# A change to a kernel

A Trainium2 kernel in raw Bass. Each change is traced through the code before it is run; then its result is given, and at the end why.

## The inputs

From the reference program:

~~~python
D_MODEL = 1024
BATCH = 1
SEQ = 256
DEPTH = 2
HEAD_DIM = 64
HEADS_PER_GROUP = 8
DILATION_GROUPS = ((128, 1), (512, 4), (2048, 16))
N_GROUPS = len(DILATION_GROUPS)
ATTN_WIDTH = N_GROUPS * HEADS_PER_GROUP * HEAD_DIM
ATTN_OUT_WIDTH = HEADS_PER_GROUP * HEAD_DIM
CONV_CH = D_MODEL
CONV_WIDTH = 31
D_FF = ((8 * D_MODEL // 3 + 255) // 256) * 256
IN_WIDTH = 3 * ATTN_WIDTH + 2 * CONV_CH + 2 * D_MODEL
ROPE_THETA = 10000.0
Q_BLOCK = 128
EPS = 1e-6
NEG = -1e30
RNN_WIDTH = 1024
RNN_BLOCKS = 16
RNN_CONV = 4
LRU_C = 8.0
NSA_HEADS = 16
NSA_KV_HEADS = 4
GQA_REP = NSA_HEADS // NSA_KV_HEADS
CMP_BLOCK = 32
CMP_STRIDE = 16
CMP_HIDDEN = 128
SLC_BLOCK = 64
SLC_TOPK = 4
WINDOW = 256
Q_CHUNK = 64
FORCE_BONUS = 1.0e4
ROPE_THETA_2 = 500000.0
ROPE_DIM = HEAD_DIM // 4
SC_WIDTH = D_MODEL
SC_CONV = 3
D_FF_2 = 2816
FFN_CONV = 3
NEG_2 = -1e30
AB_SPLITS = (RNN_WIDTH, RNN_WIDTH, NSA_HEADS * HEAD_DIM) + (NSA_KV_HEADS * HEAD_DIM,) * 6 + (3 * NSA_HEADS,)
def setup_inputs(seed=0):
    out = dict(first_inputs(seed))
    for name, value in second_inputs(seed + 1).items():
        if name != "x":
            out[name + "_2"] = value
    return out
def setup_inputs(seed=0):
    import zlib
    import numpy as np
    out = dict(_drawn_inputs(seed))
    spreads = {}
    factors = {'ffn1_norm': 2.679,
     'mix_norm': 3.199,
     'q_norm': 8.0,
     'k_norm': 8.0,
     'conv_ln_g': 2.694,
     'ffn2_norm': 3.201,
     'norm_ffn_post_2': 3.105,
     'lru_b_r_2': 8.0,
     'lru_b_i_2': 8.0,
     'cmp_pe_k_2': 45.493,
     'cmp_pe_v_2': 8.0,
     'sc_conv_b_2': 6.031,
     'ffn_conv_b_2': 3.492}
    for name, (base, spread) in spreads.items():
        noise = np.random.default_rng([zlib.crc32(name.encode()), seed]).standard_normal(out[name].shape)
        drawn = base * np.exp(spread * noise) if base else spread * noise
        out[name] = __import__('jax').numpy.asarray(drawn.astype(out[name].dtype))
    for name, factor in factors.items():
        out[name] = (out[name] * factor).astype(out[name].dtype)
    return out
~~~

## The kernel

This version passes the check below. Parts that the changes do not touch are left out, as marked.

~~~python
import math
from contextlib import ExitStack
import numpy as np
import concourse.bass as bass
from concourse import mybir
ALU = mybir.AluOpType
ACT = mybir.ActivationFunctionType
F32 = mybir.dt.float32
F32R = mybir.dt.float32r
X_AXIS = mybir.AxisListType.X
P = 128
D_MODEL = 1024
SEQ = 256
DEPTH = 2
KT = D_MODEL // P
TT = SEQ // P
D_FF = 2816
FT = D_FF // P
# ... lines 19 to 22 left out
QT = GROUPS * GT
# ... lines 24 to 36 left out
HALF_BLOCK = CMP_STRIDE // 2
# ... lines 38 to 49 left out
class Count:
    def __init__(self):
        self.count, self.now, self.per, self.before = {}, None, {}, {}
    def next(self, sem, k=1):
        self.count[sem.name] = n = self.count.get(sem.name, 0) + k
        return n if self.now is None else self.now * self.per[sem.name] + n
    def last(self, sem):
        return self.count[sem.name]
    def skip(self, sem, k):
        self.count[sem.name] = self.count.get(sem.name, 0) + k
    def turn(self, i, per):
        self.now, self.per = i, {sem.name: k for sem, k in per}
        self.before = {name: self.count.get(name, 0) for name in self.per}
# ... lines 63 to 68 left out
def vector_columns():
    at, n = {}, 0
    for l in range(DEPTH):
        for name, width in (("ffn1_norm", KT), ("mix_norm", KT), ("ffn2_norm", KT), ("final_norm", KT),
# ... lines 73 to 76 left out
                            ("ffn_post", KT), ("ffn_conv_w", FT * SHORT_TAPS), ("ffn_conv_b", FT)):
# ... lines 78 to 87 left out
for _name, _width in (("mean_all", P), ("one", 1), ("eps", 1), ("eps_sq", 1),
# ... lines 89 to 99 left out
def shape_tables():
# ... lines 101 to 103 left out
    t["mean_all"] = np.full((P, P), 1.0 / D_MODEL)
# ... lines 105 to 125 left out
    half = HD // 8
# ... lines 127 to 147 left out
    t["eps"] = np.full((P, 1), EPS)
    t["eps_sq"] = np.full((P, 1), EPS * EPS)
    return np.concatenate([t[n] for n in TABLES], 1).astype(np.float32)
def build(nc, x_in, weights, vecs_in, tables_in, bv_in, mod_in, out):
    with ExitStack() as ctx:
        def sb(name, *shape, dt=F32):
            return ctx.enter_context(nc.sbuf_tensor(name, [P, *shape], dt))
        def sem(name):
            return ctx.enter_context(nc.semaphore(name))
        x = sb("x", KT, SEQ)
        work = sb("work", KT, SEQ)
        work_row = work[:, :, :].rearrange("p k t -> p (k t)")
# ... lines 160 to 183 left out
        tiny = sb("tiny", 8, KT)
# ... lines 185 to 254 left out
        def half(b, k):
            return bank[b][:, k * SEQ:(k + 1) * SEQ]
        def two(ap):
            return ap.rearrange("p (a b) -> p a b", a=2)
        def tab(name):
            at, width = TABLES[name]
            return tabs[:, at:at + width]
        def vec(name, l, k=0, width=1):
            at = VEC[name, l] + k
            return vecs[:, at:at + width]
        def rows(ap, n):
            return ap[:, None, :].broadcast_to([P, n, ap.shape[-1]])
        def cols(ap, n):
            return ap[:, :, None].broadcast_to([P, ap.shape[1], n])
        def compression_operand(kind):
            name = ("pe_k", "pe_v")[kind]
            for t in range(2):
                at = t * (HALF_BLOCK + P)
                pe = vec(name, 0, t * HALF_BLOCK, HALF_BLOCK)
# ... lines 274 to 280 stand in the diff
        hi_ready = sem("weight_high_parts_ready")
        lo_ready = [sem(f"weight_low_part_ready{i}") for i in range(SPLIT)]
        w_used = sem("weight_tiles_used")
        pair_full = sem("pair_in_psum")
        pair_free = [sem(f"pair_bank_free{i}") for i in range(2)]
        dve_link = sem("dve_result_written")
# ... lines 287 to 292 stand in the diff
        h_ready = sem("normed_tile_ready")
        x_ready = sem("x_tiles_updated")
        y_pair = sem("mixer_output_pair_taken")
        y_down = sem("ffn_output_bank_taken")
        gate_ready = sem("activated_gate_ready")
        gate_copied = sem("gate_tile_copied")
        gate_convolved = sem("gate_tile_convolved")
        hid_ready = sem("hidden_tile_ready")
        down_full = sem("down_bank_full")
        v_bias_full = sem("v_bias_loaded")
        high_ready = sem("high_part_ready")
        h_high = sem("normed_tile_high_part_ready")
        hm_full = sem("head_mean_in_psum")
        hm_root = sem("head_root_ready")
# ... lines 307 to 376 left out
        cpt_ready = sem("compressed_probabilities_turned_ready")
        co_full = sem("compressed_output_in_psum")
        co_free = sem("compressed_output_taken")
        y2_ready = sem("nsa_rows_ready")
        yfm_full = sem("nsa_turned_in_psum")
        yfm_ready = sem("nsa_turned_ready")
        bgv_ready = sem("short_conv_gated")
        out_ready = sem("output_ready")
        out_done = sem("output_stored")
        block = ctx.enter_context(nc.Block())
        N_TILES = weights.shape[0]
        units = TT * GH
        nsa_units = TT * NSA_HEADS
        @block.sync
# ... lines 391 to 397 stand in the diff
                if n == SPLIT - 1:
                    sp.dma_start(vecs[:, KT:], vecs_in[:, KT:]).then_inc(vecs_loaded, 16)
                    sp.dma_start(tabs[:, NORM_TAB:], tables_in[:, NORM_TAB:]).then_inc(tabs_loaded, 16)
            whole = N_TILES // RAW
            with sp.Fori(1, whole) as i:
                for n in range(RAW):
                    sp.wait_ge(lo_ready[n % SPLIT], i * (RAW // SPLIT) + (n // SPLIT + 1 - RAW // SPLIT))
                    tile = weights[bass.ds(i * RAW + n, 1)].rearrange("a p w -> (a p) w")
                    sp.dma_start(w_raw[:, n, :], tile).then_inc(w_full[n], 16)
            for n in range(whole * RAW, N_TILES):
                sp.wait_ge(lo_ready[n % SPLIT], (n - RAW) // SPLIT + 1)
                sp.dma_start(w_raw[:, n % RAW, :], weights[n]).then_inc(w_full[n % RAW], 16)
            for k in range(0, KT, 2):
                sp.wait_ge(out_ready, w.next(out_ready))
                sp.dma_start(out[:, k:k + 2, :], x[:, k:k + 2, :]).then_inc(out_done, 16)
            sp.wait_ge(out_done, w.next(out_done, 16 * KT // 2))
# ... lines 414 to 434 left out
        def _(pe):
# ... lines 436 to 439 left out
            def mm(o, lhs, rhs, start=True, stop=True, sig=None, share=False):
                ins = pe.matmul(o, lhs, rhs, start=start, stop=stop, skip_group_check=share)
                if sig is not None:
                    ins.then_inc(sig, 1)
                elif state["release"]:
                    ins.then_inc(w_used, 1)
                    state["release"] = False
                return ins
# ... lines 448 to 455 left out
            def product(o, n, k, hi, lo, first, last, sig=None, share=False):
                at = slice(k * P, k * P + P)
                mm(o, w_hi[:, n, at], hi, first, False, share=share)
                mm(o, w_hi[:, n, at], lo, False, False, share=share)
                mm(o, w_lo[:, n, at], hi, False, last, sig, share)
            def pair_bank(frees="pair"):
                k = state["pair"] % 2
                if owed[k] is not None:
# ... lines 464 to 474 left out
            def column(o, each=None, sig=None, order=range(KT), hi=normed_hi, lo=normed_lo):
                n = slot()
                for k, kt in enumerate(order):
                    if each is not None:
# ... lines 479 to 482 left out
            def normed_pair(b):
                tiles = [slot(), slot()]
                for kt in range(KT):
                    pe.wait_ge(h_high, w.next(h_high))
                    at = slice(kt * P, kt * P + P)
                    for c, n in enumerate(tiles):
                        mm(half(b, c), w_hi[:, n, at], h_hi[:, kt, :], (c, kt) == (0, 0), False, share=True)
                        mm(half(b, c), w_lo[:, n, at], h_hi[:, kt, :], False, False, share=True)
                for c, n in enumerate(tiles):
                    for kt in range(KT):
                        if c == 0:
                            pe.wait_ge(h_ready, w.next(h_ready))
                        mm(half(b, c), w_hi[:, n, kt * P:kt * P + P], h_lo[:, kt, :], False, kt == KT - 1,
                           pair_full if c and kt == KT - 1 else None, share=True)
                    slot_done()
            def late_pair(b, each, early, hi, lo):
                tiles = [slot(), slot()]
                for kt in range(early):
                    pe.wait_ge(each, w.next(each))
                    for c, n in enumerate(tiles):
                        product(half(b, c), n, kt, hi(kt), lo(kt), (c, kt) == (0, 0), False, share=True)
                for c, n in enumerate(tiles):
                    for kt in range(early, KT):
                        if c == 0:
                            pe.wait_ge(each, w.next(each))
                        product(half(b, c), n, kt, hi(kt), lo(kt), False, kt == KT - 1,
                                pair_full if c and kt == KT - 1 else None, share=True)
                    slot_done()
            def column_pair(each=None, frees="pair", order=range(KT), between=None, hi=normed_hi, lo=normed_lo):
                b = pair_bank(frees)
                if each is h_ready:
                    normed_pair(b)
                    return
                column(half(b, 0), each, order=order, hi=hi, lo=lo)
                if between is not None:
                    between()
                column(half(b, 1), sig=pair_full, order=order, hi=hi, lo=lo)
            def keep_busy(count, o=half(0, 0)):
# ... lines 521 to 530 stand in the diff
                    pe.wait_ge(pair_mean_ready, w.next(pair_mean_ready))
                for kt in range(KT):
                    pe.wait_ge(sq_ready, w.next(sq_ready))
                    mm(half(6, 0), pair_mean[:, l, kt:kt + 1].broadcast_to([P, P]), work[:, kt, :], kt == 0, kt == KT - 1,
                       stat_full if kt == KT - 1 else None)
                for kt in range(KT):
                    mm(half(3, 0), tab("mean_all"), work[:, kt, :], kt == 0, kt == KT - 1, square_used)
            def ffn(mod=False, first=None):
                def down(j, par, last=False):
                    n = slot()
                    pe.wait_ge(hid_ready, w.next(hid_ready))
                    for m in range(KT):
                        product(half(m // 2, m % 2), n, m, hid_hi[:, par, :], hid_lo[:, par, :],
                                j == 0 and m % 2 == 0, last, down_full if last and m % 2 else None, share=True)
                    slot_done()
                column_pair(h_ready, None)
                if first is not None:
                    first()
                column_pair(None, None)
                down(0, 0)
                t0, p0 = state["tile"], state["pair"]
# ... lines 552 to 561 left out
                state["tile"], state["pair"] = t0 + 3 * (FT - 2), p0 + FT - 2
                down(FT - 1, (FT - 1) % 2, last=True)
            def token_product(o, tok, kt, n, at, first, last, sig=None):
                mm(o, h_hi[:, kt, tok], w_hi[:, n, at], first, False, share=True)
                mm(o, h_lo[:, kt, tok], w_hi[:, n, at], False, False, share=True)
                mm(o, h_hi[:, kt, tok], w_lo[:, n, at], False, last, sig, share=True)
# ... lines 568 to 587 left out
            def turn(o, src, sig=None):
                ins = pe.transpose(o, src, tab("identity"))
                if sig is not None:
                    ins.then_inc(sig, 1)
            def first_mixer(l):
# ... lines 593 to 596 left out
                def qk_stats(i):
# ... lines 598 to 600 left out
                    for c in range(2):
                        for qt in range(TT):
                            at = 4 * TT * (i % 2) + (c * TT + qt) * 2
                            mm(bank[2][:, at:at + 2], sq_buf[:, i % 2, c * SEQ + qt * P:c * SEQ + (qt + 1) * P],
                               tab("mean_head")[:, 0:P:HD], sig=hm_full if (c, qt) == (1, TT - 1) else None)
                def spread_roots(i):
# ... lines 607 to 609 left out
                    for c in range(2):
                        for qt in range(TT):
                            for par in range(2):
                                at = (c * TT + qt) * 2 + par
                                mm(bank[6][par * HD:(par + 1) * HD, (c * TT + qt) * P:(c * TT + qt + 1) * P],
                                   head_roots[:, i % 2, at:at + 1].broadcast_to([P, HD]), tab("identity"),
# ... lines 616 to 628 left out
                def scores(u):
# ... lines 630 to 633 left out
                    for g in range(GROUPS):
                        k0, k1 = (0, SEQ) if g == 0 else (qt * P, (qt + 1) * P)
                        at = 0 if g == 0 else SEQ + (g - 1) * P
                        mm(bank[u % 2][:, at:at + k1 - k0],
# ... lines 638 to 644 left out
                def values(u):
                    hd, qt = u // TT, u % TT
                    pe.wait_ge(pt_ready, w.next(pt_ready))
                    for b, (tt, g) in enumerate(((0, 0), (1, 0), (qt, 1), (qt, 2))):
                        mm(bank[6 + qt][:, hd * HD:(hd + 1) * HD], probs_t[:, u % 2, b * P:(b + 1) * P],
# ... lines 650 to 665 left out
                for kt in range(KT):
                    mm(half(0, 0), tab("mean_all"), conv[:, kt, :], kt == 0, kt == KT - 1,
# ... lines 668 to 674 left out
                for kt in range(KT):
                    if kt % (KT // 2) == 0:
                        pe.wait_ge(csq_ready, w.next(csq_ready))
                    mm(half(1, 0), tab("mean_all"), work[:, kt, :], kt == 0, kt == KT - 1,
# ... lines 679 to 695 left out
            def mod_cols():
# ... lines 697 to 700 left out
                for m in range(KT):
                    mm(bank[7][:, m:m + 1], mod_sum[:, part % 2, m * P:(m + 1) * P], tab("one"),
                       sig=mod_col_full if m == KT - 1 else None)
                state["release"] = release
            def recurrent_nsa_mixer():
# ... lines 706 to 710 left out
                for kind in range(2):
                    for g in range(NSA_KV):
                        mm(half(2 * kind + g // 2, g % 2), tab(f"dup{g % 2}"),
# ... lines 714 to 717 left out
                def q_rotated(i):
                    if i >= 2:
                        pe.wait_ge(qrot_free, w.next(qrot_free))
                    mm(bank[6 + i % 2][:, :], tab("rot16"), qn[:, 2 * i:2 * i + 2, :].rearrange("p a b -> p (a b)"),
                       sig=qrot_full)
                def k_rotated(kind):
                    for g in range(NSA_KV):
                        src = zk[:, kind, (g // 2) * SEQ:(g // 2 + 1) * SEQ]
                        mm(half(g // 2, g % 2), tab(f"dup{g % 2}"), src)
                        mm(half(2 + g // 2, g % 2), tab(f"rotdup{g % 2}"), src,
# ... lines 728 to 757 left out
                for kind in range(2):
                    pe.wait_ge(kcs_split, w.next(kcs_split))
                    for t in range(2):
                        n = slot()
                        at = kind * SEQ + t * NSA_KV
                        for k in range(KT):
                            first = t * 2 * HALF_BLOCK + k
                            pairs = slice(first, first + HALF_BLOCK * N_CMP + 1, HALF_BLOCK)
# ... lines 766 to 773 left out
                mm(bank[6][:, 0:NSA_KV * N_CMP], vec("wk2", 0, 0, P), hk)
                pe.wait_ge(hrep_ready, w.next(hrep_ready))
                for g in range(NSA_KV):
                    mm(bank[6][:, HD + g * HD:HD + (g + 1) * HD], hrep[:, g].rearrange("p a b -> p (a b)"),
# ... lines 778 to 783 left out
                for qt in range(TT):
                    for par in range(2):
                        for k in range(NSA_HEADS // 2):
                            hd = 2 * k + par
                            g, p0 = hd // NSA_REP, HD * par
                            mm(bank[par][:, k * CMP_ROOM:k * CMP_ROOM + N_CMP], q_half(qn, hd, qt),
# ... lines 790 to 800 left out
                    for g in range(NSA_KV):
                        mm(half(6 + g // 2, g % 2), pct[:, g * P:(g + 1) * P],
                           v4[:, g].rearrange("p a b -> p (a b)"), sig=co_full if g == NSA_KV - 1 else None)
                pe.wait_ge(co_free, w.next(co_free))
                def scores(u):
# ... lines 806 to 809 left out
                    for br in range(2):
                        mm(bank[u % 2][:, br * length:(br + 1) * length], q_half(qr, hd, qt),
# ... lines 812 to 818 left out
                def values(u):
# ... lines 820 to 825 left out
                    for br in range(2):
                        for kt in range(qt + 1):
                            at = (r * 2 + br) * HD
                            mm(bank[6 + lot % 2][:, at:at + HD],
# ... lines 830 to 888 left out
        def _(act):
# ... lines 890 to 894 left out
            def lam_exponential():
                act.wait_ge(lam_ready, w.next(lam_ready))
                act_f(tiny[:, 1, :], tiny[:, 0, :], ACT.Exp, scale=-1.0).then_inc(lam_exp, 1)
# ... lines 898 to 902 left out
                        act.wait_ge(w_used, w.next(w_used))
                    act_f(w_hi[:, n % SPLIT, :], w_raw[:, n % RAW, :], ACT.Copy).then_inc(hi_ready, 1)
                    state["split"] += 1
            def next_pair(tiles=2, wait=True):
                state["tile"] += tiles
                high_parts(state["tile"] + 1)
                if wait:
                    act.wait_ge(pair_full, w.next(pair_full))
                else:
                    w.skip(pair_full, 1)
                b = UP + state["pair"] % 2
                state["pair"] += 1
                return b, pair_free[b - UP]
            def squares(src, ready, tiles=None):
# ... lines 917 to 922 stand in the diff
                act.wait_ge(stat_full, w.next(stat_full))
                act_f(rinv[:, :], half(6, 0), ACT.Sqrt, bias=tab("eps")).then_inc(root_ready, 1)
                high_parts(state["tile"] + 2)
            def norm(ready, shift, tiles=None):
                squares(x, ready, tiles)
                for kt in range(KT):
                    act.wait_ge(scaled, w.next(scaled))
                    act_f(h_hi[:, kt, :], work[:, kt, :], ACT.Identity,
                          bias=shift[:, kt:kt + 1] if shift is not None else 0.0).then_inc(h_high, 1)
                w.skip(h_ready, KT)
            def norm_pair(shift, o):
                for kt in range(KT):
                    if kt % 2 == 0:
                        act.wait_ge(x_ready, w.next(x_ready))
                    act_f(work[:, kt, :], x[:, kt, :], ACT.Square).then_inc(sq_ready, 1)
                act.wait_ge(stat_full, w.next(stat_full))
                act_f(rinv[:, :], half(6, 0), ACT.Sqrt, bias=tab("eps_sq")).then_inc(root_ready, 1)
                high_parts(state["tile"] + 2)
                for kt in range(KT):
                    act.wait_ge(scaled, w.next(scaled))
                    act_f(h_hi[:, kt, :], work[:, kt, :], ACT.Identity,
                          bias=shift[:, kt:kt + 1] if shift is not None else 0.0).then_inc(h_high, 1)
                w.skip(h_ready, KT)
                act.wait_ge(h_ready, w.last(h_ready))
                act.wait_ge(square_used, w.next(square_used, KT))
                act_f(o, half(3, 0), ACT.Sqrt, bias=tab("eps")).then_inc(root_ready, 1)
# ... lines 949 to 952 left out
            def ffn_steps(step):
                t0 = state["tile"]
                high_parts(t0 + 2)
                with act.Fori(0, FT // 2 - 1) as i:
                    w.turn(i, [(pair_full, 2), (gate_convolved, 2 * (step is conv_step)), (w_used, 6)]
                           + [(s, 16) for s in w_full])
                    for j in range(2):
                        step(j, t0 + 3 * j)
                        high_parts(t0 + 3 * j + 5)
                w.turned(FT // 2 - 1)
                state["split"] += 3 * (FT - 4)
                for j in range(FT - 2, FT):
                    step(j % 2, t0 + 3 * j)
                    high_parts(min(t0 + 3 * j + 5, t0 + 3 * FT + 1))
                state["tile"], state["pair"] = t0 + 3 * FT, state["pair"] + FT
# ... lines 968 to 986 left out
            def first_mixer(l):
                norm(x_ready, None)
# ... lines 989 to 995 left out
                def head_root(i):
                    act.wait_ge(hm_full, w.next(hm_full))
                    act_f(head_roots[:, i % 2, :], bank[2][:, 4 * TT * (i % 2):4 * TT * (i % 2 + 1)], ACT.Sqrt,
                          bias=tab("eps")).then_inc(hm_root, 1)
# ... lines 1000 to 1014 left out
                w.skip(qk_ready, 2)
# ... lines 1016 to 1040 left out
                def conv_silu(kt):
                    act.wait_ge(cnorm, w.next(cnorm))
                    act_f(work[:, kt, :].rearrange("p (h a l) -> p h a l", h=2, l=2),
# ... lines 1044 to 1050 left out
                for k in range(0, KT, KT // 2):
                    act.wait_ge(centred, w.next(centred))
                    act_f(work[:, k:k + KT // 2, :], conv[:, k:k + KT // 2, :], ACT.Square).then_inc(csq_ready, 1)
# ... lines 1054 to 1060 left out
                act_f(rinv[:, :], half(1, 0), ACT.Sqrt, bias=tab("eps")).then_inc(croot, 1)
                gate_pair(UNIT_GATES // 2 + 1)
                high_parts(state["tile"] + 2)
                for i in range(KT // 2):
# ... lines 1065 to 1067 left out
                    for kt in (2 * i, 2 * i + 1):
                        act.wait_ge(csilu, w.next(csilu))
                        act_f(h_hi[:, kt, :], work[:, kt, :], ACT.Copy).then_inc(high_ready, 1)
# ... lines 1071 to 1082 left out
            def recurrent_nsa_mixer():
# ... lines 1084 to 1087 left out
                for k in range(0, KT, 4):
                    ins = act_f(x[:, k:k + 4, :], work[:, k:k + 4, :], ACT.Copy)
# ... lines 1090 to 1097 left out
                for kind in range(2):
                    if kind:
# ... lines 1100 to 1102 left out
                        act_f(hb[:, 0:1], tab("one"), ACT.Sigmoid)
# ... lines 1104 to 1124 left out
                for m in range(KT):
                    ins = act_f(a_exp[:, m, :], th[:, m, :], ACT.Exp, scale=tiny[:, 0, m:m + 1])
# ... lines 1127 to 1136 left out
                act_f(amp, th, ACT.Sqrt, scale=-1.0).then_inc(amp_ready, 1)
# ... lines 1138 to 1152 left out
                for kind in range(2):
                    ins = act_f(tiny[:, 6, kind:kind + 1], bank[3][:, kind * SEQ:kind * SEQ + 1], ACT.Copy)
                ins.then_inc(act_link, 1)
                act.wait_ge(act_link, w.next(act_link))
                for kind in range(2):
                    at = kind * SEQ + (N_CMP + 1) * NSA_KV
                    ins = act_f(hb[:, kind:kind + 1], bank[3][:, at:at + 1], ACT.Identity,
                                bias=tiny[:, 6, kind:kind + 1])
# ... lines 1161 to 1198 left out
                    act.wait_ge(yfm_full, w.next(yfm_full))
                    act_f(h_hi[:, 4 * (b % 2):4 * (b % 2) + 4, (b // 2) * P:(b // 2 + 1) * P],
                          bank[b][:, :].rearrange("p (k t) -> p k t", k=4), ACT.Copy).then_inc(high_ready, 1)
                for i in range(KT // 2):
                    next_pair(wait=False)
                state["pair"] += 1
            def short_conv_mixer():
                for m in range(KT):
                    b, _ = next_pair()
                    act_f(gate_a[:, m % 2, :], half(b, 0), ACT.Copy).then_inc(gate_copied, 1)
                for i in range(KT // 2):
                    next_pair(wait=i == KT // 2 - 1)
                split_high(vconv, vc_sum)
# ... lines 1212 to 1221 stand in the diff
                first_mixer(l)
                norm(res_pair, None)
                ffn_steps(plain_step)
                if l == DEPTH - 1:
                    act.wait_ge(mod_ready, w.next(mod_ready, MOD_PARTS))
                norm_pair(*((modv[:, 0, 0, :], gate_a[:, 0, :]) if l == DEPTH - 1 else (None, work[:, 0, :])))
            for l in range(DEPTH):
                if l:
                    act.wait_ge(mod_ready, w.next(mod_ready, MOD_PARTS))
                    norm(x_ready, modv[:, l, 0, :])
                recurrent_nsa_mixer() if l == 0 else short_conv_mixer()
                squares(y, y_pair)
                norm(x_ready, modv[:, l, 3, :])
# ... lines 1235 to 1237 left out
        def _(dve):
# ... lines 1239 to 1241 left out
            def first_vectors():
# ... lines 1243 to 1251 left out
                v.scalar_tensor_tensor(tiny[:, 0, :], lam, -1.0, lam, ALU.mult, ALU.max).then_inc(lam_ready, 1)
            def lam_vectors():
                lam = vec("lam", 0, 0, KT)
                v.tensor_scalar(tiny[:, 5, :], lam, -1.0, 0.0, ALU.mult, ALU.max).then_inc(dve_link, 1)
                dve.wait_ge(dve_link, w.next(dve_link))
                dve.wait_ge(lam_exp, w.next(lam_exp))
                e, s, q, r = tiny[:, 1, :], tiny[:, 2, :], tiny[:, 3, :], tiny[:, 4, :]
# ... lines 1259 to 1273 left out
                v.scalar_tensor_tensor(r, r, 2.0, tiny[:, 5, :], ALU.mult, ALU.add).then_inc(dve_link, 1)
                dve.wait_ge(dve_link, w.next(dve_link))
                v.tensor_scalar(tiny[:, 0, :], r, -8.0, None, ALU.mult)
# ... lines 1277 to 1279 left out
            def low_parts(upto):
                while state["split"] <= min(upto, N_TILES - 1):
                    n = state["split"]
                    dve.wait_ge(hi_ready, w.next(hi_ready))
                    v.tensor_tensor(w_lo[:, n % SPLIT, :], w_raw[:, n % RAW, :],
                                    w_hi[:, n % SPLIT, :].bitcast(F32), ALU.subtract
                                    ).then_inc(lo_ready[n % SPLIT], 1)
                    state["split"] += 1
            def advance(tiles=2):
                state["tile"] += tiles
                low_parts(state["tile"] + 1)
            def next_pair(tiles=2, wait=True):
                advance(tiles)
                if wait:
                    dve.wait_ge(pair_full, w.next(pair_full))
                else:
                    w.skip(pair_full, 1)
                b = UP + state["pair"] % 2
                state["pair"] += 1
                return b, pair_free[b - UP]
            def skip_pairs(n, tiles=2):
                for _ in range(n):
                    next_pair(tiles, False)
            def h_low(kt, shift):
# ... lines 1304 to 1317 stand in the diff
                for kt in range(KT):
# ... lines 1319 to 1324 stand in the diff
                dve.wait_ge(dve_link, w.next(dve_link))
                for kt in range(KT):
                    dve.wait_ge(square_used, w.next(square_used))
                    if l == 0:
                        v.scalar_tensor_tensor(work[:, kt, :], x[:, kt, :], gain[:, kt:kt + 1], rinv[:, :],
                                               ALU.mult, ALU.mult).then_inc(scaled, 1)
                    else:
                        in_order(kt, gain, rinv[:, :], scaled)
                for kt in range(KT):
                    h_low(kt, 0.0 if shift is None else shift[:, kt:kt + 1])
                low_parts(state["tile"] + 2)
            def in_order(kt, gain, root, done):
                o = work[:, kt, :].rearrange("p (a h l) -> p h a l", h=2, l=2)
                for r in range(2):
                    at = slice(r * P, (r + 1) * P)
                    ins = v.scalar_tensor_tensor(o[:, r], x[:, kt, at].rearrange("p (a l) -> p a l", l=2), gain[:, kt:kt + 1],
                                                 root[:, at].rearrange("p (a l) -> p a l", l=2), ALU.mult, ALU.mult)
                ins.then_inc(done, 1)
            def new_root(root):
                dve.wait_ge(root_ready, w.next(root_ready))
                v.reciprocal(root, root).then_inc(dve_link, 1)
                dve.wait_ge(dve_link, w.next(dve_link))
            def renew(tiles):
                gain, root = vec("final_norm", 0, 0, KT), work[:, 0, :]
                for kt in tiles:
                    v.scalar_tensor_tensor(x[:, kt, :], x[:, kt, :], gain[:, kt:kt + 1], root, ALU.mult, ALU.mult)
            def split_low(raw, done):
                for kt in range(KT):
                    if kt % 2 == 0:
                        dve.wait_ge(high_ready, w.next(high_ready))
# ... lines 1355 to 1360 stand in the diff
                for kt in range(0, KT + 2, 2):
                    if kt < KT:
                        for k in (kt, kt + 1):
                            ins = v.scalar_tensor_tensor(work[:, k, :], y[:, k, :], gain[:, k:k + 1], rinv[:, :],
                                                         ALU.mult, ALU.mult)
                        ins.then_inc(dve_link, 1)
                    if kt:
                        dve.wait_ge(dve_link, w.next(dve_link))
                        v.tensor_tensor(x[:, kt - 2:kt, :], x[:, kt - 2:kt, :], work[:, kt - 2:kt, :], ALU.add
                                        ).then_inc(done, 1)
                low_parts(state["tile"] + 2)
            def hidden(par):
                g, b = gate_a[:, par, :], UP + par
                dve.wait_ge(gate_ready, w.next(gate_ready))
# ... lines 1375 to 1393 left out
            def ffn_steps(l=None, fresh=False):
                assert state["pair"] % 2 == 0
                t0 = state["tile"]
                links = 2 * SHORT_TAPS
                at = None if l is None else (VEC["ffn_conv_w", l], VEC["ffn_conv_b", l])
                low_parts(t0 + 2)
                if at:
                    with dve.Fori(0, FT // 2 - 1) as i:
                        w.turn(i, [(gate_ready, 2), (dve_link, links), (hi_ready, 6), (gate_copied, 2)])
                        for j in range(2):
                            gate_conv(j, i * 2 + j, *at)
                            low_parts(t0 + 3 * j + 3)
                            hidden(j)
                            low_parts(t0 + 3 * j + 5)
                    w.turned(FT // 2 - 1)
                    state["split"] += 3 * (FT - 4)
                    for j in range(FT - 2, FT):
                        gate_conv(j % 2, j, *at)
                        low_parts(t0 + 3 * j + 3)
                        hidden(j % 2)
                        low_parts(min(t0 + 3 * j + 5, t0 + 3 * FT))
                else:
                    for j in range(FT):
# ... lines 1417 to 1419 left out
                        low_parts(t0 + 3 * j + 3)
                        if j < FT - 1:
                            mod_tiles(2 if j < 3 else 1)
                        low_parts(min(t0 + 3 * j + 5, t0 + 3 * FT))
                        if fresh and j == 3:
                            new_root(work[:, 0, :])
                        if fresh and j in (4, 5):
                            renew(range((j - 4) * KT // 2, (j - 3) * KT // 2))
                        if j - 2 in (2 * MOD_TURNS[0], 2 * sum(MOD_TURNS[:2])):
                            mod_vector()
                state["tile"] = t0 + 3 * FT
                w.skip(pair_full, FT)
                state["pair"] += FT
                for b in range(4):
                    dve.wait_ge(down_full, w.next(down_full))
                    if l is None:
                        v.scalar_tensor_tensor(x[:, 2 * b:2 * b + 2, :], two(bank[b][:, :]), 0.5,
# ... lines 1437 to 1443 stand in the diff
                    dve.wait_ge(dve_link, w.next(dve_link))
                    for k in range(taps):
                        for m in (m0, m0 + 1):
                            if state["conv"] % (2 * taps) >= 2:
                                dve.wait_ge(conv_link, w.next(conv_link))
                            state["conv"] += 1
                            tap = weight(m, k)
                            if k == 0:
                                ins = v.tensor_scalar(dst[:, m, :], src[:, m, k:k + SEQ], tap, bias(m),
                                                      ALU.mult, ALU.add)
                            else:
                                ins = v.scalar_tensor_tensor(dst[:, m, :], src[:, m, k:k + SEQ], tap, dst[:, m, :],
                                                             ALU.mult, ALU.add)
                            ins.then_inc(conv_link, 1)
                            yield ins
                    dve.wait_ge(conv_link, w.next(conv_link, 2))
            def first_mixer(l):
                if l == 0:
                    dve.wait_ge(tabs_loaded, w.next(tabs_loaded, 16))
                norm(vec("mix_norm", l, 0, KT))
# ... lines 1464 to 1470 left out
                for m in range(KT):
# ... lines 1472 to 1482 left out
                    low_parts(state["tile"] + 2)
# ... lines 1484 to 1487 left out
                def q_or_k(i):
# ... lines 1489 to 1494 left out
                    low_parts(state["tile"] + 2)
                    dve.wait_ge(halves_full[i % 2], w.next(halves_full[i % 2], 64))
                    v.scalar_tensor_tensor(two(t2), two(z_swapped[:, i % 2, :]), vec(gain + "_gain_swapped", l, g),
                                           rows(tab("sin"), 2), ALU.mult, ALU.mult).then_inc(rot_free, 1)
                    v.scalar_tensor_tensor(two(z), two(z), vec(gain + "_gain", l, g), rows(tab("cos"), 2),
# ... lines 1500 to 1502 left out
                def scale_heads(i):
                    dst, t0 = (qf if i < QT // 2 else kf), 2 * i % QT
                    dve.wait_ge(dve_link, w.next(dve_link))
                    dve.wait_ge(spread_full, w.next(spread_full))
                    v.tensor_tensor(dst[:, t0:t0 + 2, :], two(bank[6][:, :]), two(z_buf[:, i % 2, :]), ALU.mult
                                    ).then_inc(qk_ready, 1)
                w.skip(pair_full, QT)
# ... lines 1510 to 1516 left out
                for i in range(QT // 2):
# ... lines 1518 to 1521 left out
                    low_parts(state["tile"] + 2)
# ... lines 1523 to 1525 left out
                for u in range(units):
                    dve.wait_ge(sc_full, w.next(sc_full))
                    qt = u % TT
                    v.tensor_tensor_reduce(scores_s[:, u % 2, :], bank[u % 2][:, :], tab(f"mask{qt}"), -SCALE, -4.0 * NEG,
# ... lines 1530 to 1533 left out
                w.skip(pair_full, UNIT_GATES // 2)
                state["pair"] += UNIT_GATES // 2
                some_taps(KT * CONV_TAPS)
                v.memset(tiny[:, 7, :], 0.0).then_inc(conv_ready, 1)
                low_parts(state["tile"] + 2)
# ... lines 1539 to 1567 left out
                low_parts(state["tile"] + 2)
                dve.wait_ge(gates_ready, w.next(gates_ready))
                for i in range(KT // 2):
                    b, free = next_pair(1, wait=False)
                    for kt in (2 * i, 2 * i + 1):
                        dve.wait_ge(high_ready, w.next(high_ready))
                        v.tensor_tensor(h_lo[:, kt, :], work[:, kt, :], h_hi[:, kt, :].bitcast(F32), ALU.subtract
# ... lines 1575 to 1585 left out
                for i in range(KT // 2):
# ... lines 1587 to 1594 left out
                    v.memset(tiny[:, 7, :], 0.0).then_inc(dve_link, 1)
# ... lines 1596 to 1632 left out
            def recurrent_nsa_mixer():
# ... lines 1634 to 1659 left out
                def rotate_q(i):
                    dve.wait_ge(qrot_full, w.next(qrot_full))
                    t = two(rtmp[:, i % 2, :])
                    v.tensor_tensor(t, two(bank[6 + i % 2][:, :]), rows(tab("sin16"), 2), ALU.mult).then_inc(qrot_free, 1)
                    v.tensor_tensor(qr[:, 2 * i:2 * i + 2, :], qn[:, 2 * i:2 * i + 2, :], rows(tab("cos16"), 2),
# ... lines 1665 to 1674 left out
                v.memset(tiny[:, 7, :], 0.0).then_inc(xc_sum, 1)
# ... lines 1676 to 1685 left out
                def rotate_k(kind):
                    dve.wait_ge(kr_full, w.next(kr_full))
                    for b in range(2):
                        t = two(rtmp[:, b, :])
                        o = kr[:, kind, 2 * b:2 * b + 2, :]
                        v.tensor_tensor(t, two(bank[2 + b][:, :]), rows(tab("sin16"), 2), ALU.mult)
                        v.tensor_tensor(o, two(bank[b][:, :]), rows(tab("cos16"), 2), ALU.mult).then_inc(dve_link, 1)
# ... lines 1693 to 1710 left out
                low_parts(state["tile"] + 2)
# ... lines 1712 to 1719 left out
                low_parts(state["tile"] + 2)
# ... lines 1721 to 1723 left out
                low_parts(state["tile"])
# ... lines 1725 to 1728 left out
                low_parts(state["tile"] + 1)
# ... lines 1730 to 1734 left out
                low_parts(state["tile"] + 1)
# ... lines 1736 to 1749 left out
                for g in range(NSA_KV):
                    src = bank[6][:, HD + g * HD:HD + (g + 1) * HD]
                    ins = v.tensor_tensor(v4[:, g], rows(src, NSA_REP), cols(tab("own_rep"), HD), ALU.mult)
                ins.then_inc(cmp_ready, 1)
                for qt in range(TT):
                    dve.wait_ge(cs_full, w.next(cs_full))
                    by_parity = scc.rearrange("p (h par) n -> p par h n", par=2)
                    for par in range(2):
                        src = bank[par][:, 0:NSA_HEADS // 2 * CMP_ROOM].rearrange(
                            "p (h n) -> p h n", n=CMP_ROOM)[:, :, 0:N_CMP]
                        ins = v.scalar_tensor_tensor(by_parity[:, par], src, SCALE,
                                                     rows(tab(f"cmp{qt}"), NSA_HEADS // 2), ALU.mult, ALU.add)
# ... lines 1762 to 1775 left out
                    v.scalar_tensor_tensor(rc, rc, tab(f"seen{qt}"), gate, ALU.mult, ALU.mult).then_inc(dve_link, 1)
# ... lines 1777 to 1806 left out
                for u in range(nsa_units):
# ... lines 1808 to 1811 left out
                    for br in range(2):
                        v.tensor_tensor_reduce(s[:, br], bank[u % 2][:, br * length:(br + 1) * length],
                                               tab(f"causal{qt}"), -SCALE, -4.0 * NEG, ALU.add, ALU.min,
# ... lines 1815 to 1831 left out
                w.skip(pair_full, KT // 2)
                state["pair"] += KT // 2
                add_branches(lots - 1)
                v.memset(tiny[:, 7, :], 0.0).then_inc(y2_ready, 1)
# ... lines 1836 to 1846 left out
            def short_conv_mixer():
                v.memset(vpad[:, :, 0:SHORT_TAPS - 1], 0.0)
                for m in range(KT):
                    b, free = next_pair(wait=False)
                    dve.wait_ge(gate_copied, w.next(gate_copied))
                    v.tensor_tensor(vpad[:, m, SHORT_TAPS - 1:SHORT_TAPS - 1 + SEQ], gate_a[:, m % 2, :], half(b, 1),
                                    ALU.mult).then_inc(free, 1)
                steps = depthwise(SHORT_TAPS, vpad, vconv, lambda m, k: vec("sc_conv_w", 0, m * SHORT_TAPS + k),
                                  lambda m: vec("sc_conv_b", 0, m))
                next(steps)
                for i in range(KT // 2):
                    b, _ = next_pair()
                    for _ in range(2 * SHORT_TAPS):
                        next(steps, None)
                    v.tensor_tensor(vconv[:, 2 * i:2 * i + 2, :], vconv[:, 2 * i:2 * i + 2, :], two(bank[b][:, :]),
                                    ALU.mult).then_inc(vc_sum, 1)
                split_low(vconv, bgv_ready)
# ... lines 1864 to 1873 stand in the diff
                ffn_steps(fresh=l > 0)
                first_mixer(l)
                if l == 0:
                    lam_vectors()
                norm(vec("ffn2_norm", l, 0, KT))
                ffn_steps()
                if l == DEPTH - 1:
                    dve.wait_ge(mod_ready, w.next(mod_ready, MOD_PARTS))
                    v.tensor_tensor(pair_gain[:, l, :], vec("final_norm", l, 0, KT), modv[:, 0, 1, :], ALU.mult
                                    ).then_inc(dve_link, 1)
                    dve.wait_ge(dve_link, w.next(dve_link))
                norm_pair(l, modv[:, 0, 0, :] if l == DEPTH - 1 else None)
            for l in range(DEPTH):
                if l:
                    dve.wait_ge(mod_ready, w.next(mod_ready, MOD_PARTS))
                    norm(modv[:, l, 1, :], modv[:, l, 0, :])
# ... lines 1890 to 1894 left out
                norm(modv[:, l, 4, :], modv[:, l, 3, :])
# ... lines 1896 to 1903 left out
def weight_tiles(a):
# ... lines 1905 to 1907 left out
    def ffn(gate, up, down):
        g, u = block_tiles(gate), block_tiles(up)
        d = down.reshape(FT, P, TILE)
        add(g[0]), add(u[0])
        for j in range(1, FT):
            add(g[j]), add(u[j]), add(d[j - 1])
        add(d[FT - 1])
# ... lines 1915 to 2031 left out
~~~

## The check

Each version is built for the chip and then run in the instruction-level simulator with its race detector on. The run must end, and the outputs must be finite and agree with the reference within bounds. A version can fail by a data race, a semaphore race, a deadlock, NaN or inf, wrong values, a read of memory that it has not written, or a refusal by the build. The simulator fills memory that was never written with NaN and refuses most reads of bytes that still belong to an earlier tile. The race detector takes semaphore waits and drains, with what follows from them, as order. Queue order serves between TensorE's matmuls and transposes, except in the row-tile case below; on another engine it does not order a compute instruction's write after an earlier compute instruction's read, whatever the distance. It also counts as data races, when nothing orders them, two engines on one PSUM bank and 32-partition quadrant, reads included; two matmuls from different row tiles of one tiling mode into one bank and quadrant; and two Pool instructions in which different Q7 cores both read or both write the same 16 partitions, the cores being counted from each operand's start partition. A wait on an engine's compute instruction covers its earlier compute instructions. Most reads of SBUF or PSUM bytes last written under another tensor's name are refused, padding included.

## Change 1, to the kernel above

~~~diff
--- before.py
+++ after.py
@@ -274,7 +274,8 @@
                 yield lambda h, at=at: h[:, :, at:at + HALF_BLOCK], rows(pe, NSA_KV)
             yield lambda h: h[:, :, HALF_BLOCK:HALF_BLOCK + P], kcs[:, kind, :, 0:SEQ:2]
         norm_tab_loaded = sem("norm_tables_loaded")
-        x_loaded = sem("x_and_first_norm_factors_loaded")
+        x_half_loaded = sem("first_half_of_x_loaded")
+        x_loaded = sem("second_half_of_x_and_first_norm_factors_loaded")
         vecs_loaded = sem("vectors_loaded")
         tabs_loaded = sem("other_tables_loaded")
         w_full = [sem(f"weight_tile_full{i}") for i in range(RAW)]
@@ -287,6 +288,7 @@
         act_link = sem("act_result_written")
         pool_link = sem("pool_result_written")
         sq_ready = sem("squares_ready")
+        sq_sum = sem("squares_added_in_pairs")
         stat_full = sem("mean_square_in_psum")
         root_ready = sem("root_ready")
         scaled = sem("tile_scaled_by_rinv")
@@ -391,7 +393,8 @@
         def _(sp):
             w = Count()
             sp.dma_start(tabs[:, 0:NORM_TAB], tables_in[:, 0:NORM_TAB]).then_inc(norm_tab_loaded, 16)
-            sp.dma_start(x[:, :, :], x_in).then_inc(x_loaded, 16)
+            sp.dma_start(x[:, 0:KT // 2, :], x_in[:, 0:KT // 2, :]).then_inc(x_half_loaded, 16)
+            sp.dma_start(x[:, KT // 2:KT, :], x_in[:, KT // 2:KT, :]).then_inc(x_loaded, 16)
             sp.dma_start(vecs[:, 0:KT], vecs_in[:, 0:KT]).then_inc(x_loaded, 16)
             for n in range(RAW):
                 sp.dma_start(w_raw[:, n, :], weights[n]).then_inc(w_full[n], 16)
@@ -521,10 +524,11 @@
                 for _ in range(count):
                     mm(o[:, 0:P], tab("mean_all"), tab("mean_all"))
             def mean_squares(then=0):
-                for kt in range(KT):
-                    pe.wait_ge(sq_ready, w.next(sq_ready))
-                    mm(half(6, 0), tab("mean_all"), work[:, kt, :], kt == 0, kt == KT - 1,
-                       stat_full if kt == KT - 1 else None)
+                w.skip(sq_ready, KT)
+                for kt in (0, 1, 4, 5):
+                    if kt % 4 == 0:
+                        pe.wait_ge(sq_sum, w.next(sq_sum))
+                    mm(half(6, 0), tab("mean_all"), work[:, kt, :], kt == 0, kt == 5, stat_full if kt == 5 else None)
                 keep_busy(then)
             def mean_pair(l):
                 if l == 0:
@@ -917,6 +921,8 @@
                 for kt in range(KT):
                     if kt % 2 == 0 and ready is not None:
                         act.wait_ge(ready, w.next(ready))
+                    if kt == KT // 2 and tiles is not None:
+                        act.wait_ge(x_loaded, w.next(x_loaded, 32))
                     act_f(work[:, kt, :], src[:, kt, :], ACT.Square).then_inc(sq_ready, 1)
                 if tiles is not None:
                     high_parts(tiles)
@@ -1212,10 +1218,11 @@
                 for i in range(KT // 2):
                     next_pair(wait=False)
             act.wait_ge(norm_tab_loaded, w.next(norm_tab_loaded, 16))
-            act.wait_ge(x_loaded, w.next(x_loaded, 32))
+            act_f(tiny[:, 7, 0:1], tab("eps"), ACT.Sqrt)
+            act.wait_ge(x_half_loaded, w.next(x_half_loaded, 16))
             for l in range(DEPTH):
                 if l == 0:
-                    norm(None, None, 0)
+                    norm(None, None, 1)
                     act.wait_ge(vecs_loaded, w.next(vecs_loaded, 16))
                     first_vectors()
                 ffn_steps(plain_step)
@@ -1304,14 +1311,20 @@
                 dve.wait_ge(h_high, w.next(h_high))
                 v.scalar_tensor_tensor(h_lo[:, kt, :], work[:, kt, :], shift, h_hi[:, kt, :].bitcast(F32),
                                        ALU.add, ALU.subtract).then_inc(h_ready, 1)
+            def add_squares():
+                for k in range(0, KT, 4):
+                    dve.wait_ge(sq_ready, w.next(sq_ready, 4))
+                    v.tensor_tensor(work[:, k:k + 2, :], work[:, k:k + 2, :], work[:, k + 2:k + 4, :], ALU.add
+                                    ).then_inc(sq_sum, 1)
+                if state["tile"]:
+                    low_parts(state["tile"] + 1)
             def norm(gain, shift=None, first=False):
+                add_squares()
                 if first:
-                    low_parts(0)
+                    low_parts(1)
                 dve.wait_ge(root_ready, w.next(root_ready))
                 v.reciprocal(rinv[:, :], rinv[:, :]).then_inc(dve_link, 1)
                 dve.wait_ge(dve_link, w.next(dve_link))
-                if first:
-                    low_parts(1)
                 for kt in range(KT):
                     v.scalar_tensor_tensor(work[:, kt, :], x[:, kt, :], gain[:, kt:kt + 1], rinv[:, :],
                                            ALU.mult, ALU.mult).then_inc(scaled, 1)
@@ -1319,6 +1332,8 @@
                     h_low(kt, 0.0 if shift is None else shift[:, kt:kt + 1])
                 low_parts(state["tile"] + 2)
             def norm_pair(l, shift):
+                w.skip(sq_ready, KT)
+                low_parts(state["tile"] + 1)
                 gain = pair_gain[:, l, :]
                 dve.wait_ge(root_ready, w.next(root_ready))
                 v.reciprocal(rinv[:, :], rinv[:, :]).then_inc(dve_link, 1)
@@ -1355,6 +1370,7 @@
                     v.tensor_tensor(h_lo[:, kt, :], raw[:, kt, :], h_hi[:, kt, :].bitcast(F32), ALU.subtract
                                     ).then_inc(done, 1)
             def add_normed(gain, done):
+                add_squares()
                 dve.wait_ge(root_ready, w.next(root_ready))
                 v.reciprocal(rinv[:, :], rinv[:, :]).then_inc(dve_link, 1)
                 dve.wait_ge(dve_link, w.next(dve_link))
@@ -1437,7 +1453,6 @@
                                                x[:, 2 * b:2 * b + 2, :], ALU.mult, ALU.add).then_inc(x_ready, 1)
                     else:
                         v.tensor_copy(y[:, 2 * b:2 * b + 2, :], two(bank[b][:, :])).then_inc(y_down, 1)
-                low_parts(t0 + 3 * FT + 1)
             def depthwise(taps, src, dst, weight, bias):
                 for m0 in range(0, KT, 2):
                     v.memset(tiny[:, 7, :], 0.0).then_inc(dve_link, 1)
@@ -1864,10 +1879,10 @@
                 for i in range(KT // 2):
                     b, _ = next_pair()
                     v.tensor_copy(y[:, 2 * i:2 * i + 2, :], two(bank[b][:, :])).then_inc(y_pair, 1)
+            dve.wait_ge(x_half_loaded, w.next(x_half_loaded, 16))
             dve.wait_ge(x_loaded, w.next(x_loaded, 32))
             for l in range(DEPTH):
                 if l == 0:
-                    low_parts(2)
                     norm(vec("ffn1_norm", l, 0, KT), first=True)
                     dve.wait_ge(vecs_loaded, w.next(vecs_loaded, 16))
                     first_vectors()
~~~

### Trace

1. Hunks in order.
 - Semaphores: `x_half_loaded` and `sq_sum` are new; `x_loaded` keeps its name but now covers the second half of x and the first factors.
 - SP: the x load becomes two DMAs, tiles 0-3 and 4-7.
 - PE `mean_squares`: skips 8 of `sq_ready`, waits on `sq_sum`, and reads work tiles 0, 1, 4, 5 into bank 6.
 - ACT `squares`: a wait on `x_loaded` at kt = 4 when `tiles` is given.
 - ACT start: a `Sqrt` into `tiny[:, 7, 0:1]`, a wait on the half, and `norm(None, None, 1)`.
 - DVE: `add_squares` is new and called in `norm` and `add_normed`; `low_parts(1)` moves; `norm_pair` gets a skip and a `low_parts`; `ffn_steps` loses its last `low_parts`; the start loses `low_parts(2)` and gains a wait.

2. Load of x. The two DMAs fill `x[:, 0:4, :]` and `x[:, 4:8, :]`, with the same slices on `x_in`. `out[:, k:k + 2, :]` already addresses the output in that form. `x_half_loaded` reaches 16. `x_loaded` gets 16 from the second half and 16 from `vecs[:, 0:KT]`, and is waited at 32, the full total. The Trainium skill's DMA page says only the full count shows that all data has landed, and both waits use full counts.

3. Who reads x first? ACT squares tiles 0-3 after `x_half_loaded` at 16. At kt = 4 `tiles` is 1, so it waits `x_loaded` at 32 before tile 4. DVE waits both semaphores before anything else. Could a later `squares` call pass `tiles` and wait for 64? The printed calls `squares(y, y_pair)`, `norm(x_ready, ...)` and `norm(res_pair, None)` leave it None. ACT's last lines and the Pool code are left out.

4. The early `Sqrt`. It reads `tab("eps")`, whose first part is loaded under `norm_tab_loaded`, waited one line above; `squares` already used that column as bias at the same point. The output is [128, 1] in SBUF. DVE later writes `tiny[:, 7, :]` by memset, a write after an ACT write. DVE's first printed memset of it follows `root_ready` waits, and a wait on an ACT instruction covers ACT's earlier ones.

5. Arithmetic. With KT = 8, trip k = 0 waits `w.next(sq_ready, 4)` = 4 and forms tiles 0+2 and 1+3 in 0 and 1. Trip k = 4 waits for 8 and forms 4+6 and 5+7 in 4 and 5. PE sums 0, 1, 4, 5, so all eight squares enter once. `start` is at kt = 0, `stop` and `stat_full` at kt = 5, the last in the list. PE waits `sq_sum` 1 at kt = 0 and 2 at kt = 4. The second norm uses `sq_ready` 12 and 16 and `sq_sum` 3 and 4.

6. Do the counts stay aligned? ACT adds 8 to `sq_ready` in `squares` and in its `norm_pair`. PE skips 8 in `mean_squares` and counts 8 in `mean_pair`, whose tiles stay unpaired. DVE takes 8 in `add_squares` and skips 8 in `norm_pair`. `add_squares` runs in both DVE consumers of `squares`, namely `norm` and `add_normed`. All three counters advance by 8 for each event, and `sq_sum` by 2 on both sides.

7. Legality of the add: fp32 SBUF operands of shape [128, 2, 256], the two inputs both starting at partition 0, with the output lying exactly on the first. The Trainium skill's warning about DVE instructions concerns SBUF inputs starting in different quadrants, which is not the case here.

8. Races on work. Is DVE's scaled write to tiles 2, 3, 6, 7 ordered after its own reads in the add? Queue order does not serve for that. The chain does: the add increments `sq_sum`, PE waits it and signals `stat_full`, ACT waits that and signals `root_ready`, and DVE waits `root_ready` before `reciprocal`. Both adds lie behind the second `sq_sum`. The same chain covers PE's reads of tiles 0, 1, 4, 5. `add_normed` also waits `root_ready` before writing work.

9. ACT's next squares over work follow `x_ready`, incremented after DVE's reads as in `add_normed`: the add that increments `done` reads work tiles kt-2 and kt-1, and ACT overwrites that pair only after it. PE's lost direct wait on ACT survives through DVE, since `sq_sum` follows a `sq_ready` wait. So bank 6 and the `keep_busy` writes to bank 0 come no earlier relative to ACT's or DVE's work than before.

10. Start-up deadlock? DVE waits 4 and 8 squares, which ACT produces without needing DVE. Assuming the tile counter begins at 0 (its line is left out), `add_squares` then skips `low_parts`. `low_parts(1)` needs `hi_ready` 2; ACT runs `high_parts(1)` after the squares and before `stat_full`. Even with a non-zero start the adds are issued first, so PE can give `stat_full`. ACT's `high_parts(state["tile"] + 2)` then supplies tile 2 for the closing `low_parts` of `norm`. The old second `low_parts(1)` is subsumed.

11. Removed `low_parts(t0 + 3 * FT + 1)`. The conv tail ends with `min(t0 + 3 * j + 5, t0 + 3 * FT)`; at j = 21 this is t0+66, the tile after the FFN's last, t0+65. PE's final `down` therefore has its low part. DVE then takes `down_full`, increments `x_ready` or `y_down`, and waits squares. ACT's tail has only `high_parts` up to t0+67 before its squares, with no need of low part t0+67. After the adds, `low_parts(state["tile"] + 1)` gives t0+67. In `norm_pair` it comes first; ACT has made that high part at the FFN's end, and PE's `mean_pair` consumes no weight tile.

12. Elsewhere, after a mixer, could `low_parts(state["tile"] + 1)` in `add_squares` wait on a high part that ACT makes only after `stat_full`? The two `sq_sum` increments precede it, so PE delivers `stat_full`, ACT proceeds, and `high_parts(state["tile"] + 2)` satisfies it. No cycle closes. The overwrite of a `w_lo` slot is still gated by `hi_ready`, behind ACT's `w_used` wait.

13. The `Fori` in `ffn_steps` assumes a fixed split position on entry: `low_parts(t0 + 2)` still sets it, and the six tiles per turn (t0+3 to t0+8) match `(hi_ready, 6)`.

14. Weighing. No fault appears in the printed lines. The riskiest access is DVE's in-place add over work with its later rewrite, closed by `dve.wait_ge(root_ready, w.next(root_ready))` at the end of the `sq_sum` chain. Doubt remains over unprinted callers of `squares` and unprinted waits on `x_loaded`. The forecast is that the version passes.

Verdict before the run: it passes the check (chance of passing: 87 in 100).

### Result

The version passed the check.

## Why change 1 passed

A near version deadlocked:

~~~text
DeadlockException: Deadlock detected!
simulate(): machine quiescent with 64 timeline(s) still parked — deadlock:
  core 0 I-12605: parked on SemWait { wait: SyncWait { sync_type: semaphore, id: 123, ant_name: Some("mean_square_in_psum"), wait_mode: sem_ge_imm, wait_value: Some(1), wait_reg: None }, receive_overhead_ns: 8 }
  core 0 I-142: parked on SemWait { wait: SyncWait { sync_type: semaphore, id: 190, ant_name: Some("mod_weight_used"), wait_mode: sem_ge_imm, wait_value: Some(1), wait_reg: None }, receive_overhead_ns: 8 }
[cut]
~~~

From that version to this one (the hunks that bear on the fault; 3 others are left out):

~~~diff
--- before.py
+++ after.py
@@ -1215,8 +1219,9 @@
                     next_pair(wait=False)
             act.wait_ge(norm_tab_loaded, w.next(norm_tab_loaded, 16))
-            act.wait_ge(x_loaded, w.next(x_loaded, 32))
+            act_f(tiny[:, 7, 0:1], tab("eps"), ACT.Sqrt)
+            act.wait_ge(x_half_loaded, w.next(x_half_loaded, 16))
             for l in range(DEPTH):
                 if l == 0:
-                    norm(None, None, 0)
+                    norm(None, None, 1)
                     act.wait_ge(vecs_loaded, w.next(vecs_loaded, 16))
                     first_vectors()
@@ -1317,10 +1322,8 @@
                 add_squares()
                 if first:
-                    low_parts(0)
+                    low_parts(1)
                 dve.wait_ge(root_ready, w.next(root_ready))
                 v.reciprocal(rinv[:, :], rinv[:, :]).then_inc(dve_link, 1)
                 dve.wait_ge(dve_link, w.next(dve_link))
-                if first:
-                    low_parts(1)
                 for kt in range(KT):
                     v.scalar_tensor_tensor(work[:, kt, :], x[:, kt, :], gain[:, kt:kt + 1], rinv[:, :],
@@ -1877,8 +1880,8 @@
                     b, _ = next_pair()
                     v.tensor_copy(y[:, 2 * i:2 * i + 2, :], two(bank[b][:, :])).then_inc(y_pair, 1)
+            dve.wait_ge(x_half_loaded, w.next(x_half_loaded, 16))
             dve.wait_ge(x_loaded, w.next(x_loaded, 32))
             for l in range(DEPTH):
                 if l == 0:
-                    low_parts(2)
                     norm(vec("ffn1_norm", l, 0, KT), first=True)
                     dve.wait_ge(vecs_loaded, w.next(vecs_loaded, 16))
~~~

The easiest place to break is the start of DVE. The change puts DVE into the path of the first mean square: PE's `mean_squares` now waits `sq_sum`, which only DVE's `add_squares` raises. So DVE may wait, before those adds, for nothing that ACT makes after `act.wait_ge(stat_full, w.next(stat_full))`.

The near version kept `low_parts(2)` before the first `norm`. That loop takes tiles 0, 1 and 2, so it needs three increments of `hi_ready`. ACT, called as `norm(None, None, 0)`, makes only tile 0's high part before it waits `stat_full`; the rest come later, from `high_parts(state["tile"] + 2)`. DVE waits for ACT, ACT for PE, PE for DVE. The message shows a wait for `mean_square_in_psum` at 1, likely ACT's; DVE's own wait is not in the printed part, and `mod_weight_used` is likely a consequence.

In this version `low_parts(2)` is gone and `add_squares()` heads `norm`. The following `low_parts(1)` needs two high parts, which `norm(None, None, 1)` supplies before `stat_full`. Raising 0 to 1 alone would still leave two of three (not run).

In the kernel before the change `low_parts(2)` was harmless, because PE waited `sq_ready` from ACT directly. The rule, no cycle of waits, comes from the code; the message confirms the hang.

On a chip. No chip run of this version is shown, and a pass in the simulator leaves that open.

The trace in hindsight. The forecast was right. Step 10 decided it: "DVE waits 4 and 8 squares, which ACT produces without needing DVE", with the adds issued before any weight split. It did not spell out that the removed `low_parts(2)` would have closed a cycle, though step 1 lists its removal. Recounted: `low_parts(1)` takes two `hi_ready`; at j = 21 the tail of `ffn_steps` reaches min(t0+68, t0+66) = t0+66; ACT reaches t0+67.

Step 10 assumed a tile counter of 0, and the loop of `high_parts` is partly left out; step 4 inferred that `eps` lies in the first table part. The pass settles for the simulator the doubts of step 14 over unprinted callers and waits.

To carry over. When a reduction gains a stage on another engine, check every wait that stands ahead of that stage in the engine's program: none may need something that is produced only after the reduction's result. Here that includes the weight-split waits at start-up, which were harmless while DVE was outside the path.
